# A change to a kernel

A Trainium2 kernel in Tile. Each change is traced through the code before it is run; then its result is given, and at the end why.

## The inputs

From the reference program:

~~~python
D_MODEL = 1024
BATCH = 1
SEQ = 512
DEPTH = 1
HEAD_DIM = 64
N_HEADS = D_MODEL // HEAD_DIM
SWA_Q_HEADS = 3 * N_HEADS // 8
NSA_Q_HEADS = SWA_Q_HEADS
FOX_HEADS = N_HEADS - SWA_Q_HEADS - NSA_Q_HEADS
KV_HEADS = 2
GQA_GROUP = SWA_Q_HEADS // KV_HEADS
Q_BLOCK = 128
SWA_WINDOW = 128
CMP_BLOCK = 32
CMP_STRIDE = 16
SEL_BLOCK = 64
SEL_TOP_N = 8
NSA_WINDOW = 512
SEL_Q_CHUNK = 32
SEL_FORCE = 1.0e4
FORGET_BIAS_INIT = 3.0
N_EXPERTS = 32
TOP_K = 4
D_EXPERT = D_MODEL
SWIGLU_LIMIT = 7.0
SWIGLU_ALPHA = 1.702
MOE_BLOCK = 128
LN_EPS = 1e-5
FOX_W = FOX_HEADS * HEAD_DIM
SWA_QW = SWA_Q_HEADS * HEAD_DIM
NSA_QW = NSA_Q_HEADS * HEAD_DIM
KV_W = KV_HEADS * HEAD_DIM
COL_SIZES = (FOX_W, FOX_W, FOX_W, FOX_HEADS,
             SWA_QW, KV_W, KV_W,
             NSA_QW, KV_W, KV_W, KV_W, KV_W, KV_W, KV_W, 3 * NSA_Q_HEADS)
N_IN_COLS = sum(COL_SIZES)
FOX_F_OFFSET = 3 * FOX_W
kernel_name = "hybrid_fox_swa_nsa_moe_deepnorm"
_drawn_inputs = setup_inputs
def setup_inputs(seed: int = 0) -> dict:
    key = jax.random.key(seed)
    ks = jax.random.split(key, 18)
    beta = (8.0 * DEPTH) ** -0.25
    L, D = DEPTH, D_MODEL
    def nrm(k, shape, scale):
        return scale * jax.random.normal(k, shape, jnp.float32)
    x = nrm(ks[0], (BATCH, SEQ, D), 1.0)
    w_in = nrm(ks[1], (L, D, N_IN_COLS), D ** -0.5)
    b_in = nrm(ks[2], (L, N_IN_COLS), 0.01).at[:, FOX_F_OFFSET:FOX_F_OFFSET + FOX_HEADS].add(FORGET_BIAS_INIT)
    sinks = nrm(ks[3], (L, SWA_Q_HEADS), 0.5)
    cmp_pe = nrm(ks[4], (L, 2, CMP_BLOCK, HEAD_DIM), 0.02)
    cmp_w1 = nrm(ks[5], (L, 2, CMP_BLOCK * HEAD_DIM, HEAD_DIM), (CMP_BLOCK * HEAD_DIM) ** -0.5)
    cmp_w2 = nrm(ks[6], (L, 2, HEAD_DIM, HEAD_DIM), HEAD_DIM ** -0.5)
    w_out = nrm(ks[7], (L, D, D), beta * D ** -0.5)
    ln1_g = 1.0 + nrm(ks[8], (L, D), 0.02)
    ln1_b = nrm(ks[9], (L, D), 0.02)
    router_w = nrm(ks[10], (L, D, N_EXPERTS), D ** -0.5)
    router_b = nrm(ks[11], (L, N_EXPERTS), 0.01)
    w_gate_up = nrm(ks[12], (L, N_EXPERTS, D, 2 * D_EXPERT), D ** -0.5)
    b_gate_up = nrm(ks[13], (L, N_EXPERTS, 2 * D_EXPERT), 0.01)
    w_down = nrm(ks[14], (L, N_EXPERTS, D_EXPERT, D), beta * D_EXPERT ** -0.5)
    b_down = nrm(ks[15], (L, N_EXPERTS, D), 0.01)
    ln2_g = 1.0 + nrm(ks[16], (L, D), 0.02)
    ln2_b = nrm(ks[17], (L, D), 0.02)
    return {"x": x, "w_in": w_in, "b_in": b_in, "sinks": sinks,
            "cmp_pe": cmp_pe, "cmp_w1": cmp_w1, "cmp_w2": cmp_w2, "w_out": w_out,
            "ln1_g": ln1_g, "ln1_b": ln1_b, "router_w": router_w, "router_b": router_b,
            "w_gate_up": w_gate_up, "b_gate_up": b_gate_up, "w_down": w_down,
            "b_down": b_down, "ln2_g": ln2_g, "ln2_b": ln2_b}
def setup_inputs(seed=0):
    import zlib
    import numpy as np
    out = dict(_drawn_inputs(seed))
    spreads = {}
    factors = {'sinks': 4.712,
     'cmp_pe': 8.0,
     'router_b': 3.604,
     'b_gate_up': 8.0,
     'b_down': 8.0,
     'ln2_g': 2.858,
     'ln2_b': 2.874}
    for name, (base, spread) in spreads.items():
        noise = np.random.default_rng([zlib.crc32(name.encode()), seed]).standard_normal(out[name].shape)
        drawn = base * np.exp(spread * noise) if base else spread * noise
        out[name] = jnp.asarray(drawn.astype(out[name].dtype))
    for name, factor in factors.items():
        out[name] = (out[name] * factor).astype(out[name].dtype)
    return out
~~~

## The kernel

This version passes the check below. Parts that the changes do not touch are left out, as marked.

~~~python
from contextlib import ExitStack
import concourse.bass as bass
import concourse.tile as tile
from concourse import mybir
from concourse._compat import with_exitstack
FT = mybir.dt.float32
I32 = mybir.dt.int32
BF = mybir.dt.bfloat16
FR = mybir.dt.float32r
U32 = mybir.dt.uint32
AF = mybir.ActivationFunctionType
OP = mybir.AluOpType
AX = mybir.AxisListType
PSUM = bass.MemoryType.PSUM
DRAM = bass.MemoryType.DRAM
P = 128
S = 512
D = 1024
NT = S // P
HD = 64
NC_CMP = 31
NE = 32
TOPK = 4
SL, NG, NQ = 32, 3, 4
CAP = SL * NG
# ... lines 26 to 32 stand in the diff
BIG = 1.0e30
SLOPES = [2.0 ** (-8.0 * i / 12) for i in range(1, 13)]
SWA_SL = SLOPES[0::2]
NSA_SL = SLOPES[1::2]
QSC = HD ** -0.5
C_FQ, C_FK, C_FV, C_FF = 0, 256, 512, 768
C_SQ, C_SK, C_SV = 772, 1156, 1284
C_NQ, C_NKC, C_NVC, C_NKS, C_NVS, C_NKW, C_NVW, C_NG = 1412, 1796, 1924, 2052, 2180, 2308, 2436, 2564
R_FQ, R_FK, R_SQ, R_SK, R_SV, R_NQ, R_NKC, R_NVC, R_NKS, R_NKW = 0, 2, 4, 7, 8, 9, 12, 13, 14, 16
N_ROWS = 18
def dram_ap(ap, offset, dims):
    return bass.AP(tensor=ap.tensor, offset=ap.offset + offset, ap=dims)
@with_exitstack
def layer(ctx, tc, x, w_in, b_in, sinks, cmp_pe, cmp_w1, cmp_w2, w_out, ln1_g, ln1_b,
          router_w, router_b, w_gate_up, b_gate_up, w_down, b_down, ln2_g, ln2_b, out, dbg=None):
# ... lines 48 to 50 left out
    orow = out.rearrange("b s d -> (b s) d")
    consts = ctx.enter_context(tc.tile_pool(name="consts", bufs=1))
    dpool = ctx.enter_context(tc.tile_pool(name="dpool", bufs=1, space=DRAM))
    x1d = dpool.tile([S * NQ, 256], FT, name="x1d")
    accd = dpool.tile([S * NQ, 256], FT, name="accd")
    chunks = []
    order = []
    for e in range(NE + 1):
        if e < NE:
            order += [("gu", e, k) for k in range(8)]
        if e > 0:
            order += [("dn", e - 1, n) for n in range(4)]
    wt = {}
    state = {"next": 0}
    def fetch(pool, pin=False):
        kind, e, k = order[state["next"]]
        t = pool.tile([P, 2, 1024], FT, name="wring", tag="wring")
# ... lines 68 to 72 left out
        if pin:
            tc.keep_in_program_order(ins)
        wt[order[state["next"]]] = t
        state["next"] += 1
    ident = consts.tile([P, P], FT, name="ident")
    slots = []
    def ring_pool(n):
        p = ctx.enter_context(tc.tile_pool(name=f"ring{len(slots)}", bufs=n, side="left", reuse_waits="tile"))
        slots.extend([p] * n)
    def x1_pool():
        p = ctx.enter_context(tc.tile_pool(name="x1p", bufs=1, side="left", reuse_waits="tile"))
        return (p.tile([P, NT, 1024], FT, name="x1all"), p.tile([G, 2048], BF, name="bpart"),
                p.tile([G, NE], BF, name="bsel"))
    def token_pool():
        p = ctx.enter_context(tc.tile_pool(name="xgp", bufs=1, side="left", reuse_waits="tile"))
        return [p.tile([P, 768], FT, name=f"xg{i}") for i in range(3)]
    def prefetch(n=NE, pin=False):
        for _ in range(min(n, len(slots) - state["next"])):
            fetch(slots[state["next"]], pin)
    routing, x1all, bpart, bsel, xgb = attention(tc, locals())
    moe(ctx, tc, locals())
def attention(tc, env):
    nc = tc.nc
    ident, xrow = env["ident"], env["xrow"]
# ... lines 97 to 99 left out
    left, right, heads = ExitStack(), ExitStack(), ExitStack()
    def pool(stack, name, bufs=1, **kw):
        return stack.enter_context(tc.tile_pool(name=name, bufs=bufs, side="right" if stack in (right, heads) else "left",
                                                reuse_waits="tile", **kw))
# ... lines 104 to 108 left out
    psum = right.enter_context(tc.tile_pool(name="psum", bufs=2, space=PSUM))
    late = ExitStack()
    mix_n = late.enter_context(tc.tile_pool(name="mix_n", bufs=1, side="right", reuse_waits="tile"))
    wp = late.enter_context(tc.tile_pool(name="wp", bufs=3, side="right", reuse_waits="tile"))
    nsa = ExitStack()
    hpool = nsa.enter_context(tc.tile_pool(name="heads", bufs=1, side="right", reuse_waits="tile"))
    nsap = nsa.enter_context(tc.tile_pool(name="nsap", bufs=1, side="right", reuse_waits="tile"))
    proj = ExitStack()
    xp = proj.enter_context(tc.tile_pool(name="xp", bufs=1, side="left"))
    cmp_ = ExitStack()
    cp = cmp_.enter_context(tc.tile_pool(name="cmp", bufs=1, side="left"))
# ... lines 120 to 122 left out
    nc.vector.tensor_scalar(ident, dist[:, S - P:], 0.0, None, op0=OP.is_equal)
    routing = Routing(tc, env["consts"], dist)
    nc.scalar.preload_act_table_set("natural_log_exp_and_others")
    xr = [cp.tile([P, D], FT, name="xr", tag="c4", bufs=6) for _ in range(NT)]
    def load_x(t):
        for h in range(2 if t == 0 else 1):
            cs = slice(h * 512, (h + 1) * 512) if t == 0 else slice(0, D)
            nc.sync.dma_start(xr[t][:, cs], xrow[t * P:(t + 1) * P, cs])
    def load_piece(segs, k0=0, k1=8):
        n = sum(m for _, m in segs)
# ... lines 133 to 139 left out
    def split_piece(piece, eng=nc.gpsimd, pin=False):
# ... lines 141 to 144 left out
        ins = nc.scalar.copy(h[:, :m], raw[:, :m])
        if pin:
            tc.keep_in_program_order(ins)
        eng.tensor_tensor(l[:, :m], raw[:, :m], h[:, :m].bitcast(FT), op=OP.subtract)
# ... lines 149 to 158 left out
    nc.vector.tensor_scalar(tri, dist[:, S - P:], 0.0, BIG, op0=OP.is_lt, op1=OP.mult)
# ... lines 160 to 172 left out
    nc.vector.tensor_scalar(bcm, bc, 0.0, BIG, op0=OP.is_lt, op1=OP.mult)
# ... lines 174 to 176 left out
    for h in range(6):
        nc.vector.tensor_scalar(bcs[:, :, h, :], bc, NSA_SL[h], None, op0=OP.mult)
# ... lines 179 to 183 left out
    for t in range(NT):
        for a in range(2):
            pt = psum.tile([P, S], FT, name="xTp", tag="pj" if a else "pt")
            for k in range(4):
                nc.tensor.transpose(pt[:, k * P:(k + 1) * P], xr[t][:, (4 * a + k) * P:(4 * a + k + 1) * P], ident)
            v = pt.rearrange("p (k q) -> p k q", k=4)
            dst = (slice(None), slice(4 * a, 4 * a + 4), slice(t * P, (t + 1) * P))
            nc.scalar.copy(xh[dst], v)
            nc.vector.tensor_tensor(xl[dst], v, xh[dst].bitcast(FT), op=OP.subtract)
# ... lines 193 to 195 left out
    nc.tensor.transpose(bps[:, :N_ROWS], brow, ident[:N_ROWS, :N_ROWS])
# ... lines 197 to 200 left out
    def proj_t(c0, row):
# ... lines 202 to 206 left out
        for q in ((0, 256), (256, S)) if row == R_NKC else ((0, S),):
            qs = slice(*q)
            for k in range(8):
                for n_, (a, b) in enumerate(((wh, xh), (wh, xl), (wl, xh))):
# ... lines 211 to 213 left out
        nc.scalar.activation(t, ps, AF.Identity, bias=bscl[:, row:row + 1], scale=scl[:, row:row + 1])
        return t
    HALF = [slice(0, HD), slice(HD, P)]
    def query_pair(c0, row, dst0, dst1, eng=nc.vector):
        t = proj_t(c0, row)
        for h, d in enumerate((dst0, dst1)):
            a, b = HALF[h], HALF[1 - h]
            nc.scalar.copy(d[a, :], t[a, :])
            eng.tensor_tensor(d[b, :], t[a, :], d[a, :].bitcast(FT), op=OP.subtract)
    def key_pair(c0, row, dst0, dst1, eng=nc.vector):
        t = proj_t(c0, row)
        for h, (dh, dl) in enumerate((dst0, dst1)):
            a, b = HALF[h], HALF[1 - h]
            nc.scalar.copy(dh[a, :], t[a, :])
            eng.tensor_tensor(dl[a, :], t[a, :], dh[a, :].bitcast(FT), op=OP.subtract)
            nc.scalar.copy(dh[b, :], t[a, :])
            nc.vector.tensor_copy(dl[b, :], dl[a, :].bitcast(FT))
    def proj_v(segs, dst, bias):
        n = sum(m for _, m in segs)
        halves = [split_piece(load_piece(segs, 4 * a, 4 * a + 4)) for a in range(2)]
        for t in range(NT):
            ps = psum.tile([P, S], FT, name="pjv", tag="pj")
            for k in range(8):
                wh, wl = halves[k // 4]
                ts = slice(t * P, (t + 1) * P)
                for n_, (a, b) in enumerate(((xh, wh), (xh, wl), (xl, wh))):
                    nc.tensor.matmul(ps[:, :n], a[:, k, ts], b[:, k % 4, :], start=(k == 0 and n_ == 0),
                                     stop=(k == 7 and n_ == 2))
            nc.vector.tensor_add(dst[:, t, :], ps[:, :n], bias)
    def bias_rows(segs, name):
        n = sum(m for _, m in segs)
# ... lines 245 to 252 left out
    for u, (c0, row) in enumerate(((C_NKC, R_NKC), (C_NVC, R_NVC))):
# ... lines 254 to 256 left out
        w1c.append(w1t)
        x2 = cp.tile([P, 2, S], FT, name="x2", tag="c4", bufs=6)
        nc.vector.tensor_copy(x2[:HD, 0, :], k32[:HD, :])
        nc.scalar.copy(x2[HD:, 0, :S - 1], k32[:HD, 1:])
        nc.vector.tensor_copy(x2[:HD, 1, :], k32[HD:, :])
        nc.scalar.copy(x2[HD:, 1, :S - 1], k32[HD:, 1:])
        xs.append(x2)
# ... lines 264 to 275 left out
    for u in range(2):
        nc.tensor.transpose(pp[:, u * 16:(u + 1) * 16], pe_r[:, u], ident[:16, :16])
# ... lines 278 to 280 left out
    for u in range(2):
        blk = cp.tile([P, 16, 2, NC_CMP], FT, name="blk", tag="c4", bufs=6)
        for h in range(2):
            src = xs[u][:, h]
            wnd = bass.AP(tensor=src.tensor, offset=src.offset, ap=[list(src.ap[0]), [2, 16], [16, NC_CMP]])
            (nc.gpsimd if h else nc.vector).tensor_tensor(blk[:, :, h, :], wnd,
                                                          peT[:, u, :, None].to_broadcast([P, 16, NC_CMP]), op=OP.add)
# ... lines 288 to 296 left out
    nc.scalar.activation(x3, x3, AF.Exp, scale=-2.0 * 0.7978845608028654)
# ... lines 298 to 310 left out
    for h in range(6):
        r = slice(32 * (h % 4), 32 * (h % 4 + 1))
        vp = psum.tile([P, S], FT, name="vp", tag="sc", bufs=3)
# ... lines 314 to 329 left out
    for a, m in ((0, 4), (1, 2)):
        cs = psum.tile([P, S], FT, name="cs", tag="sc", bufs=3)
# ... lines 332 to 337 left out
    for i0 in (0, 2):
        pt = psum.tile([P, 2, 192], FT, name="cpt", tag="pt")
# ... lines 340 to 351 left out
    nc.scalar.activation(cma, cma, AF.Exp, scale=-1.0)
# ... lines 353 to 360 left out
    for i in range(NT):
        pt = psum.tile([P, S], FT, name="pt", tag="pt")
# ... lines 363 to 375 left out
    def soft(ps, n, bias, slope, init, nm, den, pr=None):
# ... lines 377 to 381 left out
    def probs_t(pr, n, r, pool=False, more=None):
# ... lines 383 to 386 left out
        pt = psum.tile([P, S], FT, name="pt", tag="pt")
# ... lines 388 to 440 left out
    mix_fs = late.enter_context(tc.tile_pool(name="mix_fs", bufs=1, side="right", reuse_waits="tile"))
    hpool = pool(heads, "heads")
    fox = ExitStack()
    fp = fox.enter_context(tc.tile_pool(name="fox", bufs=1, side="left", reuse_waits="tile"))
# ... lines 445 to 450 left out
    nc.scalar.activation(z, z, AF.Exp, scale=-1.0)
    nc.scalar.activation(z, z, AF.Ln, bias=1.0)
# ... lines 453 to 471 left out
    part = fp.tile([P, S], BF, name="cpart")
    dec = fp.tile([P, S], BF, name="dec")
    nc.vector.tensor_copy(part, cr)
    nc.gpsimd.tensor_tensor(cr, cr, part, op=OP.subtract)
    nc.vector.tensor_scalar(dec, part, sel[:, 0:1], None, op0=OP.mult)
    for j in (1, 2):
        part = fp.tile([P, S], BF, name="cpart")
# ... lines 479 to 512 left out
    sp = swa.enter_context(tc.tile_pool(name="swa", bufs=1, side="right", reuse_waits="tile"))
# ... lines 514 to 520 left out
    nc.vector.tensor_scalar(bs, bd, float(P), BIG, op0=OP.is_ge, op1=OP.mult)
# ... lines 522 to 527 left out
    pt = psum.tile([P, S], FT, name="pt", tag="pt")
# ... lines 529 to 536 left out
    x1all, bpart, bsel = env["x1_pool"]()
    env["ring_pool"](NA[0])
    outq = []
    def load_out(q):
        cs = slice(q * 256, (q + 1) * 256)
# ... lines 542 to 584 left out
    nc.vector.tensor_reduce(sel, ident[:G, :G].rearrange("p (j e) -> p e j", j=3), AX.X, OP.add)
    nc.vector.tensor_copy(bsel, sel)
    for c in range(4):
        cs = slice(c * 512, (c + 1) * 512)
        r = work.tile([P, S], FT, name="bres", tag="q32", bufs=2)
        for j in range(3):
            nc.sync.dma_start(r[j * NE:(j + 1) * NE, :], env["b_gate_up"][0, :, cs])
        nc.scalar.copy(bpart[:, cs], r[:G, :])
        nc.vector.tensor_tensor(r[:G, :], r[:G, :], bpart[:, cs], op=OP.subtract)
        for j in (1, 2):
            nc.scalar.copy(bpart[j * NE:(j + 1) * NE, cs], r[j * NE:(j + 1) * NE, :])
        j = slice(2 * NE, G)
        nc.vector.tensor_tensor(r[j, :], r[j, :], bpart[j, cs], op=OP.subtract)
        nc.scalar.copy(bpart[j, cs], r[j, :])
    swa.close()
    heads.close()
# ... lines 601 to 603 left out
    def fold():
        gps = psum.tile([P, S], FT, name="gps", tag="sc", bufs=3)
        nc.tensor.transpose(gps[:, :16], gbr, ident[:16, :16])
        nc.vector.tensor_copy(gbT, gps[:, :16].rearrange("p (j k) -> p j k", j=2))
        rps = psum.tile([P, S], FT, name="rps", tag="sc", bufs=3)
        for j in range(2):
            for k in range(8):
                nc.tensor.matmul(rps[:, j * NE:(j + 1) * NE], gbT[:, j, k:k + 1].to_broadcast([P, P]), rw[:, k, :],
# ... lines 612 to 614 left out
        nc.vector.tensor_tensor(rw, rw, gbT[:, 0, :, None].to_broadcast([P, 8, NE]), op=OP.mult)
    lp = psum.tile([P, NT, P], FT, name="lp", tag="ot", bufs=1)
    def turn(t, q):
        pt = psum.tile([P, S], FT, name="pt", tag="pt")
        for k in range(2):
            kk = 2 * q + k
            ins = nc.tensor.transpose(pt[:, k * P:(k + 1) * P], x1all[:, t, kk * P:(kk + 1) * P], ident)
            if q == 3:
                tc.keep_in_program_order(ins)
        x1t = work.tile([P, 2, P], FT, name="x1t", tag="x1t", bufs=2)
        nc.scalar.copy(x1t, pt[:, :256].rearrange("p (k q) -> p k q", k=2))
        for k in range(2):
            nc.tensor.matmul(lp[:, t, :NE], x1t[:, k, :], rw[:, 2 * q + k, :], start=(t == q == k == 0),
                             stop=(q == 3 and k == 1), skip_group_check=True)
    def router(t, rs):
        lg = routing.gd[:, t, :]
        nc.vector.scalar_tensor_tensor(lg, rsum, rs[:, 1:2], rb, op0=OP.mult, op1=OP.add)
        nc.vector.scalar_tensor_tensor(lg, lp[:, t, :NE], rs[:, 0:1], lg, op0=OP.mult, op1=OP.add)
        routing.pick(small, t, lg)
    picked = []
    def select(t):
        if t == 0:
            picked.extend(psum.tile([P, 4, CAP], FT, name="sel", tag="sc", bufs=3) for _ in range(2))
        for k in range(8):
            tc.keep_in_program_order(
                nc.tensor.matmul(picked[k // 4][:, k % 4, :], x1all[:, t, k * P:(k + 1) * P], routing.oh0[:, t, :],
                                 start=(t == 0 and k % 4 == 0), stop=(t == NT - 1), skip_group_check=True))
    def first_rows(xt):
        for k in range(8):
            nc.scalar.activation(xt[:, k % 2::2, SL * (k // 2):SL * (k // 2 + 1)],
                                 picked[k // 4][:, k % 4, :].rearrange("p (g s) -> p g s", g=NG), AF.Identity,
                                 scale=gbT[:, 0, k:k + 1], bias=gbT[:, 1, k:k + 1])
    def scaled(t, gb):
        for a in range(2):
            v = x1all[:, t, a * S:(a + 1) * S]
            eng = nc.gpsimd if NORM1[t][a] == "p" else nc.vector
            eng.tensor_tensor(v, v, gb[:, 0, a * S:(a + 1) * S], op=OP.mult)
            eng.tensor_tensor(v, v, gb[:, 1, a * S:(a + 1) * S], op=OP.add)
        nc.scalar.dma_start(env["x1d"].rearrange("(s c) d -> s (c d)", c=NQ)[t * P:(t + 1) * P, :], x1all[:, t, :])
    mix = {5 + c: (mnh, mnl, c) for c in range(3)}
    mix.update({c: (mfh, mfl, c) for c in range(5)})
    st = rsm.tile([P, NT, 4, 6], FT, name="bnst")
    def product(q, t, rows, first, last, ps, parts):
        ts = slice(t * P, (t + 1) * P)
        for r in rows:
            mh, ml, c = mix[r]
            wh, wl = parts[r // 4]
            for n_, (a, b) in enumerate(((mh, wh), (mh, wl), (ml, wh))):
                ins = nc.tensor.matmul(ps, a[:, c, ts], b[:, r % 4, :], start=(first and r == rows[0] and n_ == 0),
                                       stop=(last and r == rows[-1] and n_ == 2), skip_group_check=True)
                if q == 3:
                    tc.keep_in_program_order(ins)
    def residual(q, t, ps):
        cs = slice(q * 256, (q + 1) * 256)
        nc.vector.scalar_tensor_tensor(x1all[:, t, cs], x1all[:, t, cs], ALPHA, ps, op0=OP.mult, op1=OP.add)
        nc.vector.bn_stats(st[:, t, q, :], x1all[:, t, cs])
    def close(t):
        turn(t, 3)
        mv = small.tile([P, 2], FT, name="mv", tag="mv")
        nc.vector.bn_aggr(mv, st[:, t])
        rs = small.tile([P, 2], FT, name="rs", tag="rs")
        nc.scalar.activation(rs[:, 0:1], mv[:, 1:2], AF.Ln, bias=routing.eps)
        nc.scalar.activation(rs[:, 0:1], rs[:, 0:1], AF.Exp, scale=-0.5)
        nc.vector.scalar_tensor_tensor(rs[:, 1:2], mv[:, 0:1], -1.0, rs[:, 0:1], op0=OP.mult, op1=OP.mult)
        router(t, rs)
        for a in range(2):
            v = x1all[:, t, a * S:(a + 1) * S]
            nc.scalar.activation(v, v, AF.Identity, bias=rs[:, 1:2], scale=rs[:, 0:1])
    fold()
    for q in range(4):
        parts = [split_piece(outq.pop(0)) for _ in range(2)]
# ... lines 686 to 689 left out
        if q < 3:
            pss = [psum.tile([P, 2, 256], FT, name="op", tag="pj") for _ in range(2)]
            halves = ([5, 6, 7, 4], [0, 1, 2, 3]) if q == 0 else ([4, 5, 6, 7], [0, 1, 2, 3])
            for n_, rows in enumerate(halves):
# ... lines 694 to 698 left out
        else:
            for t in range(NT):
# ... lines 701 to 703 left out
                if t == NT - 1:
                    late.close()
                    xgb = env["token_pool"]()
                    env["ring_pool"](NA[2])
                    gb = env["slots"][-1].tile([P, 2, D], FT, name="gb", tag="wring")
                    for j, src in enumerate((env["ln1_g"], env["ln1_b"])):
                        nc.sync.dma_start(gb[:, j], dram_ap(src, 0, [[0, P], [1, D]]))
                    env["prefetch"](NA[2] - 1, True)
                if t > 1:
                    routing.place(work, psum, t - 2)
                if t > 0:
                    close(t - 1)
            close(NT - 1)
            select(0)
            routing.place(work, psum, 2)
            select(1)
            routing.place(work, psum, 3)
            select(2)
            select(3)
            first_rows(xgb[0].rearrange("p (a q) -> p a q", a=6))
            routing.gates_of(rsm, work)
            for t in range(NT):
                scaled(t, gb)
    right.close()
    return routing, x1all, bpart, bsel, xgb
class Routing:
    def __init__(self, tc, pool, dist):
# ... lines 731 to 733 left out
        self.msk = pool.tile([P, NT, NE], BF, name="msk")
        self.pos = pool.tile([P, NE, NT], FT, name="pos")
        self.val = pool.tile([P, NE, NT, 5], BF, name="val")
# ... lines 737 to 742 left out
        self.us = pool.tile([P, P], BF, name="us")
        nc.vector.tensor_scalar(self.us, dist[:, S - P:], 0.0, None, op0=OP.is_lt)
        self.mhalf = pool.tile([P, 1], FT, name="mhalf")
        nc.gpsimd.memset(self.mhalf, -0.5)
        self.eps = pool.tile([P, 1], FT, name="eps")
        nc.gpsimd.memset(self.eps, EPS)
        self.on = pool.tile([P, P], BF, name="on")
        nc.gpsimd.memset(self.on, 1.0)
        self.slot = pool.tile([P, NG * P], BF, name="slot")
        nc.gpsimd.iota(self.slot, pattern=[[SL, NG], [0, NQ], [1, SL]], base=0, channel_multiplier=0, **kw)
# ... lines 753 to 758 left out
        nc.vector.tensor_reduce(self.cm, cf[:, 1:4], AX.X, OP.add)
        nc.vector.tensor_scalar(self.cm, self.cm, -float(NQ), None, op0=OP.add)
        self.big = pool.tile([P, 1], FT, name="big")
        nc.vector.tensor_scalar(self.big, pio, float(NQ * S), self.cm, op0=OP.add, op1=OP.subtract)
    def pick(self, small, t, lg):
# ... lines 764 to 769 left out
        nc.vector.tensor_tensor(oh, self.ie[:, :, None].to_broadcast([P, NE, TOPK]),
                                i8[:, None, :TOPK].to_broadcast([P, NE, TOPK]), op=OP.is_equal)
        nc.vector.tensor_reduce(self.msk[:, t, :], oh, AX.X, OP.max)
    def place(self, work, psum, t):
        nc, msk = self.nc, self.msk
# ... lines 775 to 777 left out
        for u in range(t + 1):
            self.tc.keep_in_program_order(
                nc.tensor.matmul(pp[:, :NE], self.us if u == t else self.on, msk[:, u, :], start=(u == 0), stop=(u == t)))
        nc.scalar.copy(self.pos[:, :, t], pp[:, :NE])
        nc.vector.scalar_tensor_tensor(self.oh0[:, t, :].rearrange("p (g s) -> p g s", g=NG),
                                       self.slot.rearrange("p (g c s) -> p g c s", g=NG, c=NQ)[:, :, 0, :],
                                       self.pos[:, 0, t:t + 1], msk[:, t, 0:1][:, :, None].to_broadcast([P, NG, SL]),
                                       op0=OP.is_equal, op1=OP.mult)
        nc.scalar.activation(self.val[:, :, t, 1], msk[:, t, :], AF.Copy, scale=float(512 * t))
    def gates_of(self, pool, work):
        nc, gd = self.nc, self.gd
        gs = pool.tile([P, NT], FT, name="gs")
        nc.vector.tensor_scalar(gs, self.v8[:, :, 0], -1.0, None, op0=OP.mult)
        for t in range(NT):
            nc.scalar.activation(gd[:, t, :], gd[:, t, :], AF.Exp, bias=gs[:, t:t + 1])
        r1 = work.tile([P, NT * NE], FT, name="r1", tag="q32", bufs=2).rearrange("p (t e) -> p t e", t=NT)
        part = [self.val[:, :, :, j].rearrange("p e t -> p t e") for j in (0, 2, 3, 4)]
        nc.vector.tensor_scalar(part[0], self.msk, self.tokp, None, op0=OP.mult)
        nc.vector.tensor_tensor(gd, gd, self.msk, op=OP.mult)
        nc.vector.tensor_reduce(gs, gd, AX.X, OP.add)
        nc.vector.reciprocal(gs, gs)
        nc.vector.tensor_tensor(gd, gd, gs[:, :, None].to_broadcast([P, NT, NE]), op=OP.mult)
        nc.vector.tensor_copy(part[1], gd)
        nc.vector.tensor_tensor(r1, gd, part[1], op=OP.subtract)
        nc.vector.tensor_copy(part[2], r1)
        nc.vector.tensor_tensor(part[3], r1, part[2], op=OP.subtract)
    def places(self, a, pos, pin=False):
        n = pos.shape[1]
        ins = self.nc.vector.tensor_tensor(a, self.slot[:, None, :].to_broadcast([P, n, NG * P]),
                                           pos[:, :, None].to_broadcast([P, n, NG * P]), op=OP.is_equal)
        if pin:
            self.tc.keep_in_program_order(ins)
        return a
    def listed(self, ip, o, a, val):
        for g in range(NG):
# ... lines 813 to 815 left out
    def rows(self, pool, v, n, ix):
        nc = self.nc
        inv = pool.tile([P, n, NG], FT, name="inv", tag="inv")
        nc.vector.tensor_scalar(inv, v[:, :, :, 0], 0.0, self.big, op0=OP.is_equal, op1=OP.mult)
        nc.vector.scalar_tensor_tensor(inv, v[:, :, :, 0], self.cm, inv, op0=OP.add, op1=OP.add)
        nc.vector.tensor_add(ix, inv, v[:, :, :, 1])
    def gates(self, pool, v, n, gw):
        g = pool.tile([P, n, NG], FT, name="gsum", tag="inv")
        self.nc.vector.tensor_add(g, v[:, :, :, 4], v[:, :, :, 3])
        self.nc.vector.tensor_add(gw, g, v[:, :, :, 2])
def moe(ctx, tc, env):
    nc = tc.nc
    ident, routing, x1all = env["ident"], env["routing"], env["x1all"]
    x1d, accd, fetch, order, wt, state = (env[k] for k in ("x1d", "accd", "fetch", "order", "wt", "state"))
    slots, orow, bpart, bsel = env["slots"], env["orow"], env["bpart"], env["bsel"]
    b_gate_up, b_down, xgb = env["b_gate_up"], env["b_down"], env["xgb"]
# ... lines 832 to 839 stand in the diff
    def fetch_next(pin=False):
        if state["next"] < len(order):
            fetch(slots[state["next"] % nring], pin)
    def loads():
        bd = [mk.tile([P, 6, P], FT, name="bd", tag="at").rearrange("p a b -> p (a b)") for _ in range(2)]
        for hf in range(2):
            for t in range(NT):
                tc.keep_in_program_order(nc.sync.dma_start(bd[hf][t * NE:(t + 1) * NE, :512],
                                                           b_down[0, :, hf * 512:(hf + 1) * 512]))
        return bd
    def start_sum(bd):
        gt = rt.tile([P, P], FT, name="gt")
        gp = pst.tile([P, 512], FT, name="gp", tag="tr")
        nc.tensor.transpose(gp[:, :P], routing.gd.rearrange("p t e -> p (t e)"), ident)
        nc.vector.tensor_copy(gt, gp[:, :P])
        for t in range(NT):
            r = slice(t * NE, (t + 1) * NE)
            for hf in range(2):
                sl = slice(hf * 512, (hf + 1) * 512)
                ps = pst.tile([P, 512], FT, name="ip", tag="tr")
                nc.tensor.matmul(ps, gt[r, :], bd[hf][r, :512], start=True, stop=True)
                nc.vector.scalar_tensor_tensor(x1all[:, t, sl], x1all[:, t, sl], ALPHA, ps, op0=OP.mult, op1=OP.add)
            nc.gpsimd.dma_start(accd.rearrange("(s c) d -> s (c d)", c=NQ)[t * P:(t + 1) * P, :], x1all[:, t, :])
    nbi = rt.tile([P, NE + 1], I32, name="nbi")
    thr = rt.tile([P, NE], I32, name="thr")
    def count():
        cnt = rt.tile([P, NE], FT, name="cnt")
        cp = pst.tile([P, 512], FT, name="cp", tag="tr")
        for t in range(NT):
            nc.tensor.matmul(cp[:, :NE], routing.on, routing.msk[:, t, :], start=(t == 0), stop=(t == NT - 1))
        nc.vector.tensor_copy(cnt, cp[:, :NE])
        nbf = rt.tile([P, NE + 1], FT, name="nbf")
        nc.vector.tensor_scalar(nbf[:, :NE], cnt, float(CAP), None, op0=OP.is_gt)
        cge = rt.tile([P, NE], FT, name="cge")
# ... lines 874 to 878 left out
        nc.vector.tensor_scalar(thr, cnt, float(2 * SL), None, op0=OP.is_gt)
    bases = [0, 1] + list(range(2, NE, 2))
    ixs, gwt = {}, {}
    def plan(e0):
        n = next((b for b in bases if b > e0), NE) - e0
        ip = pst.tile([P, 512], FT, name="ixp", tag="tr")
        for e in range(n):
            a = mk.tile([P, NT, NG * P], BF, name="places", tag="places")
            routing.places(a, routing.pos[:, e0 + e], pin=e0 == 1)
            routing.listed(ip, e * 5 * NG, lambda t: a[:, t], routing.val[:, e0 + e])
        v = mk.tile([P, n, NG, 5], FT, name="ixv", tag="ixv")
        nc.vector.tensor_copy(v, ip[:, :n * 5 * NG].rearrange("p (e g v) -> p e g v", g=NG, v=5))
        ix = rt.tile([P, n, NG], I32, name="ix", tag="ix", bufs=3)
        gw = rt.tile([P, n, NG], FT, name="gw", tag="gw", bufs=3)
        routing.rows(msm, v, n, ix)
        routing.gates(msm, v, n, gw)
        for e in range(n):
            ixs[e0 + e] = [ix[:, e, g:g + 1] for g in range(NG)]
            gwt[e0 + e] = [gw[:, e, g:g + 1] for g in range(NG)]
    for i in (1, 2):
        nc.gpsimd.memset(xgb[i], 0.0)
    def gather(ix, i):
        xg = xgb[i % 3]
        for g in range(NG):
            nc.gpsimd.indirect_dma_start(out=xg[:, g * 256:(g + 1) * 256], out_offset=None, in_=x1d,
                                         in_offset=bass.IndirectOffsetOnAxis(ap=ix[g], axis=0),
                                         bounds_check=NQ * S - 1, oob_is_err=False)
        return xg
    def transposed(src, tag, bufs):
        dst = mk.tile([P, 6, P], FT, name=tag, tag=tag, bufs=bufs)
        for a, n in ((0, 4), (4, 2)):
            pt = pst.tile([P, 512], FT, name="tp", tag="tr")
            for u in range(n):
                tc.keep_in_program_order(
                    nc.tensor.transpose(pt[:, u * P:(u + 1) * P], src[:, (a + u) * P:(a + u + 1) * P], ident))
            nc.scalar.copy(dst[:, a:a + n], pt[:, :n * P].rearrange("p (u q) -> p u q", q=P))
        return dst
    def listed(xt, k, g):
        return xt[:, 2 * g + k % 2, SL * (k // 2):SL * (k // 2 + 1)]
# ... lines 918 to 920 left out
    def groups(more, full, part):
        full()
        if more is None:
            part()
        else:
            with tc.If(more > 0):
                part()
    def gate_up(xt, weights, pick, more=None, between={}):
        ps = gups
        def column_tiles(lhs, w, start, stop, gs):
            for g in gs:
                for c in range(NQ):
                    nc.tensor.matmul(ps[SL * c:SL * (c + 1), g, :], lhs(g), w[:, c * 512:(c + 1) * 512], start=start,
                                     stop=stop)
        def rows(w, k, gs):
            if k == 0:
                column_tiles(lambda g: pick.to_broadcast([G, SL]), bpart, True, False, gs)
            column_tiles(lambda g: listed(xt, k, g), w, False, k == 7, gs)
        step = 1 if more is None else 2
        for k0 in range(0, 8, step):
            ws = {}
            def full():
                for k in range(k0, k0 + step):
                    ws[k] = weights(k).rearrange("p a c -> p (a c)")
                    rows(ws[k], k, range(2))
            groups(more, full, lambda: [rows(w, k, range(2, NG)) for k, w in ws.items()])
            between.get(k0 + step - 1, lambda: None)()
        return ps
    def act(ps):
        v = ps.rearrange("p g (f u) -> p g f u", u=2)
        ga = mk.tile([P, 3, 256], FT, name="ga", tag="ga", bufs=1)
        nc.vector.tensor_scalar(ga, v[:, :, :, 0], 7.0, None, op0=OP.min)
        up = mk.tile([P, 3, 256], FT, name="up", tag="up", bufs=1)
        nc.vector.tensor_scalar(up, v[:, :, :, 1], 7.0, -7.0, op0=OP.min, op1=OP.max)
        sg = mk.tile([P, 3, 256], FT, name="sg", tag="sg", bufs=1)
        nc.scalar.activation(sg, ga, AF.Sigmoid, scale=1.702)
# ... lines 957 to 963 stand in the diff
                for g in gs:
                    for c in range(NQ):
                        nc.tensor.matmul(ya[SL * c:SL * (c + 1), g, :], listed(at, k, g),
                                         w[:, k % 2, c * 256:(c + 1) * 256], start=(k == 0 and g % 2 == 0),
                                         stop=(k == 7), skip_group_check=True)
        for k0 in (0, 4):
            ws = {}
            def full():
                for k in (k0, k0 + 2):
# ... lines 973 to 987 stand in the diff
            w = wt.pop((kind, e, k))
            fetch_next()
# ... lines 990 to 995 stand in the diff
        xgs[e] = gather(ixs[e], e)
    start = loads()
    hid = act(gate_up(xgb[0].rearrange("p (a q) -> p a q", a=6), ring("gu", 0), bsel[:, 0:1], None,
                      {3: lambda: begin(1), 5: lambda: plan(0), 6: lambda: (start_sum(start), count()), 7: lambda: (fetch_next(), begin(2))}))
    xt = transposed(xgs.pop(1), "xt", 1)
    more = {}
    for e in range(1, NE + 1):
        if e < NE:
            at = []
            if e + 2 < NE:
# ... lines 1006 to 1020 stand in the diff
    extra = ctx.enter_context(tc.tile_pool(name="more", bufs=2))
    w_gate_up, w_down = env["w_gate_up"], env["w_down"]
    wm = [slots[-1].tile([P, 2, 1024], FT, name=f"wm{k}", tag="wring") for k in range(4)]
    why = "a count of blocks, at most ceil(S / CAP)"
    nmax = -(-S // CAP) - 1
    some = nc.values_load(nbi[0:1, NE:NE + 1], min_val=0, max_val=nmax, skip_runtime_bounds_check_because=why)
    with tc.If(some > 0):
        with tc.For_i(0, NE) as e:
            pick = extra.tile([G, 1], BF, name="pick", bufs=1)
            nc.vector.tensor_copy(pick, bsel[:, bass.ds(e, 1)])
            col = extra.tile([P, NT], FT, name="col", bufs=1)
            cval = extra.tile([P, NT, 5], BF, name="cval", bufs=1)
            nc.vector.tensor_copy(col[:, None, :], routing.pos[:, bass.ds(e, 1), :])
            nc.vector.tensor_copy(cval[:, None], routing.val[:, bass.ds(e, 1), :, :])
            nb = nc.values_load(nbi[0:1, bass.ds(e, 1)], min_val=0, max_val=nmax,
                                skip_runtime_bounds_check_because=why)
            with tc.For_i(0, nb):
                nc.vector.tensor_scalar(col, col, -float(CAP), None, op0=OP.add)
                ip = pst.tile([P, 512], FT, name="ixp", tag="tr")
                a = mk.tile([P, NT, NG * P], BF, name="places", tag="places")
                routing.places(a, col)
                routing.listed(ip, 0, lambda t: a[:, t], cval)
                v = extra.tile([P, 1, NG, 5], FT, name="vm", bufs=1)
                nc.vector.tensor_copy(v, ip[:, :5 * NG].rearrange("p (e g v) -> p e g v", g=NG, v=5))
                ix = extra.tile([P, 1, NG], I32, name="ixm", bufs=1)
                gw = extra.tile([P, 1, NG], FT, name="gwm", bufs=1)
                routing.rows(msm, v, 1, ix)
                routing.gates(msm, v, 1, gw)
                ixg = [ix[:, 0, g:g + 1] for g in range(NG)]
                def stream(src, view):
                    def get(k):
                        t = wm[k % 4]
                        nc.sync.dma_start(t, view(src, k))
                        return t
                    return get
                def gu_view(w, k):
                    return w[0, bass.ds(e, 1), k * P:(k + 1) * P, :].rearrange("o p (a c) -> (o p) a c", a=2)
                def dn_view(w, k):
                    return w[0, bass.ds(e, 1), k * 256:(k + 1) * 256, :].rearrange("o (a p) c -> p (o a) c", p=P)
                xg = gather(ixg, 0)
                hm = act(gate_up(transposed(xg, "xt", 1), stream(w_gate_up, gu_view), pick))
                down(transposed(hm, "at", 2), stream(w_down, dn_view), ixg, [gw[:, 0, g:g + 1] for g in range(NG)])
# ... lines 1063 to 1094 stand in the diff
def kernel(**inputs):
    import numpy as _np
    import concourse.bacc as _bacc
    import concourse.tile as _tile
    from concourse import mybir as _mybir
    from concourse.bass_utils import run_bass_kernel_spmd as _run
    nc = _bacc.Bacc("TRN2", target_bir_lowering=False, num_devices=1)
    arrays, args = {}, []
    for name in _INS:
        a = _np.ascontiguousarray(inputs[name])
        arrays[f"in_{name}_dram"] = a
        args.append(nc.dram_tensor(f"in_{name}_dram", a.shape, _mybir.dt.from_np(a.dtype), kind="ExternalInput").ap())
    for i, (shape, dtype) in enumerate(_OUTS):
        dt = _mybir.dt.from_np(_np.dtype(dtype))
        args.append(nc.dram_tensor(f"out_{i}_dram", shape, dt, kind="ExternalOutput").ap())
# ... lines 1110 to 1113 left out
~~~

## The check

Each version is built for the chip and then run in the instruction-level simulator with its race detector on. The run must end, and the outputs must be finite and agree with the reference within bounds. A version can fail by a data race, a semaphore race, a deadlock, NaN or inf, wrong values, a read of memory that it has not written, or a refusal by the build. The simulator fills memory that was never written with NaN and refuses most reads of bytes that still belong to an earlier tile. Tile gives a tile its slot at its first write; tiles of one tag take their slots in the order in which the code first writes them, while other ready work may be reordered; a deadlock over slots is found when the kernel is built.

## Change 1, to the kernel above

~~~diff
--- before.py
+++ after.py
@@ -26,7 +26,6 @@
 G = 3 * NE
 NA = (7, 6, 5)
 NORM1 = ["pp", "vv", "pv", "vv"]
-NORM2 = ["vp", "vp", "mv", "vv"]
 PRN, PTN = 6, 3
 ALPHA = 2.0 ** 0.25
 EPS = 1e-5
@@ -832,8 +831,9 @@
     rt = ctx.enter_context(tc.tile_pool(name="rt", bufs=1, side="right", reuse_waits="tile"))
     mk = ctx.enter_context(tc.tile_pool(name="mk", bufs=2, side="right", reuse_waits="tile"))
     msm = ctx.enter_context(tc.tile_pool(name="msm", bufs=4, side="right", reuse_waits="tile"))
-    psg = ctx.enter_context(tc.tile_pool(name="psg", bufs=1, space=PSUM))
-    pst = ctx.enter_context(tc.tile_pool(name="pst", bufs=3, space=PSUM))
+    banks = ExitStack()
+    psg = banks.enter_context(tc.tile_pool(name="psg", bufs=1, space=PSUM, reuse_waits="tile"))
+    pst = banks.enter_context(tc.tile_pool(name="pst", bufs=3, space=PSUM, reuse_waits="tile"))
     nring = len(slots)
     gups = psg.tile([P, NG, 512], FT, name="gu")
     yaps = psg.tile([P, NQ, 256], FT, name="ya")
@@ -957,7 +957,7 @@
         nc.vector.tensor_mul(ga, ga, sg)
         nc.vector.scalar_tensor_tensor(ga, up, 1.0, ga, op0=OP.add, op1=OP.mult)
         return ga.rearrange("p g f -> p (g f)")
-    def down(at, weights, ix, gw, more=None):
+    def down(at, weights, ix, gw, more=None, y=None):
         ya = yaps
         def rows(w, k0, gs):
             for k in (k0, k0 + 1):
@@ -973,15 +973,19 @@
                     ws[k] = weights(k // 2)
                     rows(ws[k], k, range(2))
             groups(more, full, lambda: [rows(w, k, range(2, NG)) for k, w in ws.items()])
-        y = mk.tile([P, 768], FT, name="y", tag="y", bufs=1)
+        kept = y is not None
+        if not kept:
+            y = mk.tile([P, 768], FT, name="y", tag="y", bufs=1)
         sc = []
         for g in range(NG):
             cs = slice(g * 256, (g + 1) * 256)
             nc.scalar.activation(y[:, cs], ya[:, g, :], AF.Copy, scale=gw[g])
+            if kept:
+                continue
             sc.append(nc.gpsimd.indirect_dma_start(out=accd, out_offset=bass.IndirectOffsetOnAxis(ap=ix[g], axis=0),
                                                    in_=y[:, cs], in_offset=None, bounds_check=NQ * S - 1,
                                                    oob_is_err=False, compute_op=OP.add))
-        for a, b in ((0, 1), (0, 2), (1, 2)):
+        for a, b in () if kept else ((0, 1), (0, 2), (1, 2)):
             tc.declare_no_dep(sc[b].ins, sc[a].ins, reason="a token is in an expert's list once")
     def ring(kind, e):
         def get(k):
@@ -990,6 +994,24 @@
             return w
         return get
     xgs = {}
+    who = xgb[(NE - 3) % 3].bitcast(BF)[:, :NT * P].rearrange("p (t q) -> p t q", t=NT)
+    spread, ylast = [], []
+    def last_places():
+        a = mk.tile([P, NT, NG * P], BF, name="places", tag="places")
+        routing.places(a, routing.pos[:, NE - 1])
+        for t in range(NT):
+            nc.vector.tensor_tensor(who[:, t], ident, routing.msk[:, t, NE - 1:].to_broadcast([P, P]), op=OP.mult)
+        w = slots[len(order) % nring + 1].tile([P, 2, 1024], FT, name="spread", tag="wring")
+        w = w.rearrange("p a c -> p (a c)")[:, :NG * NT * P].rearrange("p (g t q) -> p g t q", g=NG, t=NT)
+        for g in range(NG):
+            pt = pst.tile([P, 512], FT, name="tp", tag="tr")
+            for t in range(NT):
+                tc.keep_in_program_order(nc.tensor.matmul(pt[:, t * P:(t + 1) * P], a[:, t, g * P:(g + 1) * P], who[:, t],
+                                                          start=True, stop=True))
+            nc.scalar.copy(w[:, g], pt.rearrange("p (t q) -> p t q", t=NT))
+        spread.append(w)
+        y = slots[len(order) % nring + 2].tile([P, 2, 1024], FT, name="ylast", tag="wring")
+        ylast.append(y.rearrange("p a c -> p (a c)")[:, :768])
     def begin(e):
         if e in bases:
             plan(e)
@@ -1006,15 +1028,16 @@
                 begin(e + 2)
             more[e] = third(e)
             ps = gate_up(xt, ring("gu", e), bsel[:, e:e + 1], more[e],
-                         {3: lambda: at.append(transposed(hid, "at", 2))})
+                         {3: lambda: at.append(transposed(hid, "at", 2)),
+                          5: lambda: last_places() if e == NE - 1 else None})
             if e + 1 < NE:
                 xt = transposed(xgs.pop(e + 1), "xt", 1)
         else:
             at = [transposed(hid, "at", 2)]
-        down(at[0], ring("dn", e - 1), ixs[e - 1], gwt[e - 1], more.pop(e - 1, None))
+        down(at[0], ring("dn", e - 1), ixs[e - 1], gwt[e - 1], more.pop(e - 1, None), ylast[0] if e == NE else None)
         if e < NE:
             hid = act(ps)
-    gb = slots[0].tile([P, 2, D], FT, name="gb2", tag="wring")
+    gb = slots[len(order) % nring].tile([P, 2, D], FT, name="gb2", tag="wring")
     for j, src in enumerate((env["ln2_g"], env["ln2_b"])):
         tc.keep_in_program_order(nc.sync.dma_start(gb[:, j], dram_ap(src, 0, [[0, P], [1, D]])))
     g2, b2 = gb[:, 0], gb[:, 1]
@@ -1063,32 +1086,47 @@
     av = accd.rearrange("(s c) d -> s (c d)", c=NQ)
     for t in range(NT):
         nc.sync.dma_start(x1all[:, t, :], av[t * P:(t + 1) * P, :])
-    norms = []
+    banks.close()
+    psf = ctx.enter_context(tc.tile_pool(name="psf", bufs=1, space=PSUM, reuse_waits="tile"))
+    pair = [psf.tile([P, NQ, 512], FT, name=f"sums{a}") for a in range(2)]
+    sums = [pair[t // 2][:, :, t % 2 * 256:(t % 2 + 1) * 256] for t in range(NT)]
+    st = msm.tile([P, NQ, 6], FT, name="bnst", bufs=1)
+    part = msm.tile([P, NT, 2, 2], FT, name="part", bufs=1)
+    mv = msm.tile([P, NT, 2], FT, name="mv", bufs=1)
+    x1q = x1all.rearrange("p t (c d) -> p t c d", c=NQ)
+    g2, b2 = (v.rearrange("p (c d) -> p c d", c=NQ) for v in (g2, b2))
     for t in range(NT):
-        x1 = x1all[:, t, :]
-        mv = msm.tile([P, 2], FT, name="mv", tag="mv")
-        st = msm.tile([P, 2, 6], FT, name="bnst", tag="bnst")
+        for g in range(NG):
+            for c in range(NQ):
+                r = slice(SL * c, SL * (c + 1))
+                nc.tensor.matmul(sums[t][:, c, :], spread[0][r, g, t, :], ylast[0][r, g * 256:(g + 1) * 256],
+                                 start=(g == t % 2 == 0), stop=False, skip_group_check=True)
+        for c in range(NQ):
+            nc.tensor.matmul(sums[t][:, c, :], ident, x1q[:, t, c, :], start=False, stop=True, skip_group_check=True)
+        if t == 0:
+            for c in range(NQ):
+                nc.vector.bn_stats(st[:, c, :], sums[t][:, c, :])
+            nc.vector.bn_aggr(mv[:, 0], st)
+            nc.vector.tensor_scalar(mv[:, 0, 1:2], mv[:, 0, 1:2], EPS, None, op0=OP.add)
+        else:
+            for a in range(2):
+                h = slice(2 * a, 2 * a + 2)
+                nc.scalar.activation(x1q[:, t, h], sums[t][:, h], AF.Copy, scale=1.0 / D,
+                                     accum_out=part[:, t, 0, a:a + 1])
+                nc.scalar.activation(x1q[:, t, h], sums[t][:, h], AF.Square, scale=D ** -0.5,
+                                     accum_out=part[:, t, 1, a:a + 1])
+            nc.vector.tensor_tensor(mv[:, t, :], part[:, t, :, 0], part[:, t, :, 1], op=OP.add)
+            neg = msm.tile([P, 1], FT, name="neg", tag="neg")
+            nc.vector.scalar_tensor_tensor(neg, mv[:, t, 0:1], mv[:, t, 0:1], mv[:, t, 1:2], op0=OP.mult,
+                                           op1=OP.subtract)
+            nc.vector.tensor_scalar(mv[:, t, 1:2], neg, -1.0, EPS, op0=OP.mult, op1=OP.add)
+        nc.gpsimd.tensor_tensor(mv[:, t, 1:2], mv[:, t, 1:2], routing.mhalf, op=OP.pow)
         for a in range(2):
-            nc.vector.bn_stats(st[:, a, :], x1[:, a * 512:(a + 1) * 512])
-        nc.vector.bn_aggr(mv, st)
-        rs = msm.tile([P, 2], FT, name="rs", tag="rs")
-        nc.vector.tensor_scalar(rs[:, 0:1], mv[:, 1:2], EPS, None, op0=OP.add)
-        nc.gpsimd.tensor_tensor(rs[:, 0:1], rs[:, 0:1], routing.mhalf, op=OP.pow)
-        if "v" * 2 != NORM2[t]:
-            nc.vector.scalar_tensor_tensor(rs[:, 1:2], mv[:, 0:1], -1.0, rs[:, 0:1], op0=OP.mult, op1=OP.mult)
-        norms.append((mv, rs))
-    for t, (mv, rs) in enumerate(norms):
-        for a in range(2):
-            cs = slice(a * 512, (a + 1) * 512)
-            v = x1all[:, t, cs]
-            if NORM2[t][a] == "v":
-                nc.vector.scalar_tensor_tensor(v, v, mv[:, 0:1], g2[:, cs], op0=OP.subtract, op1=OP.mult)
-                nc.vector.scalar_tensor_tensor(v, v, rs[:, 0:1], b2[:, cs], op0=OP.mult, op1=OP.add)
-            else:
-                nc.scalar.activation(v, v, AF.Identity, bias=rs[:, 1:2], scale=rs[:, 0:1])
-                (nc.vector if NORM2[t][a] == "m" else nc.gpsimd).tensor_tensor(v, v, g2[:, cs], op=OP.mult)
-                nc.gpsimd.tensor_tensor(v, v, b2[:, cs], op=OP.add)
-            nc.sync.dma_start(orow[t * P:(t + 1) * P, cs], v)
+            h = slice(2 * a, 2 * a + 2)
+            v = x1q[:, t, h]
+            nc.vector.scalar_tensor_tensor(v, sums[t][:, h], mv[:, t, 0:1], g2[:, h], op0=OP.subtract, op1=OP.mult)
+            nc.vector.scalar_tensor_tensor(v, v, mv[:, t, 1:2], b2[:, h], op0=OP.mult, op1=OP.add)
+            nc.sync.dma_start(orow[t * P:(t + 1) * P, a * S:(a + 1) * S], x1all[:, t, a * S:(a + 1) * S])
 _INS = ['x', 'w_in', 'b_in', 'sinks', 'cmp_pe', 'cmp_w1', 'cmp_w2', 'w_out', 'ln1_g', 'ln1_b', 'router_w',
         'router_b', 'w_gate_up', 'b_gate_up', 'w_down', 'b_down', 'ln2_g', 'ln2_b']
 _OUTS = [((1, 512, 1024), 'float32')]
~~~

### Trace

1. Hunks in order.
- `NORM2` is removed; its only uses were in the removed tail.
- `psg` and `pst` move into `banks` with `reuse_waits="tile"`.
- `down` gains `y`, a kept output with no scatter.
- `who` is a bf16 view of `xgb[2]`. `last_places` uses tag `places`, a `tr` bank and two `wring` tiles.
- The e = 31 gate_up gets a callback at 5, and the last `down` gets `ylast[0]`.
- `gb` moves from `slots[0]` to `slots[len(order) % nring]`.
- The tail closes `banks`, opens `psf` with two four-bank tiles, sums by matmul, and normalises from PSUM.

2. Bank budget. Before closing, `gups` takes 3 x 2 KiB (3 banks), `yaps` takes 4 x 256 x 4 B = 4 KiB (2 banks) and `pst` takes 3, which makes 8. Each `pair` tile is 4 x 512 x 4 B = 8 KiB, or 4 banks, so two of them need all 8. `banks.close()` comes after the overflow loop, and no later printed line names `pst`, `gups` or `yaps`. The space is free when `psf` opens, and its tiles wait for the releases of the old ones. Those last accessors are `act` for `gups`, the Copy activations for `yaps`, and evacuation copies for `tr`.

3. Ring rotation. nring = 7 + 6 + 5 = 18. The order holds 256 + 128 = 384 entries, and 384 % 18 = 6. So `gb` uses slots[6] (first ring), `spread` slots[7] and `ylast` slots[8] (both second ring, 6 buffers). Are all fetches issued before `spread` enters the ring? Prefetch stops at 17 and one extra `fetch_next` runs in the first gate_up, so consuming tile i has fetched up to i + 18. Fetch 383 is issued at i = 365. gu of e = 31 is 368..375, so nothing more is fetched by then.

4. Which tiles are displaced? The second ring holds 367..372. `spread`, written first, takes the slot of 367, the last dn(29) tile, used in the e = 30 trip. `ylast` is first written in the last `down` and takes the slot of 368, gu(31) k = 0, whose uses, conditional group included, ended at k0 = 0. `gb` takes the slot of 366, also dn(29). First writes follow the code order, so no wait on a later instruction arises. `wm` stays in the third ring.

5. Does the callback fire? For e = 31 `more` is `third(e)`; if it is a register value, step = 2 and the keys reached are 1, 3, 5, 7. With None every k is reached. Key 5 is met on either path, outside the `tc.If`. It therefore runs before `ylast[0]` is read at e = 32.

6. Is `who` free? Gathers use `xgb[i % 3]`: 29 goes to 2, 30 to 0, 31 to 1. Expert 29 was transposed before the e = 29 gate_up. No later gather targets `xgb[2]`; the overflow loop gathers into 0. 512 bf16 elements are 1024 B of a 3072 B row. The write follows the transposes by the tracked dependency on the same tile.

7. Contents of `spread`. `slot` is 32g + s, repeated for c. `places` sets a[token, t, 128g + 32c + s] = 1 where pos equals 32g + s, without a mask, so unselected tokens match too. `who[:, t]` is identity times the mask of expert 31. The product is out[32c + s, q] = a[q]·msk[q], so unselected tokens vanish. Four matmuls with start=True share one bank; each is a complete group, and clearing written-bits leaves data intact. The copy writes [P, 4, 128] for each g, which covers all 1536 columns.

8. Kept output. Row 32c + s of `y[:, g]` holds quarter c of slot 32g + s. All three g are written, so 768 columns have data. If the third group was skipped, `ya[:, 2]` holds an earlier expert's finite sums (the first `down` passes more=None). Are these harmless? With no more than 64 tokens, the slots from 64 up have gate 0 and `spread` 0, so the term is zero. Positions from 96 up go through the overflow loop into `accd`. Leaving `sc` empty pairs with the empty loop `() if kept`.

9. Sum matmuls, t = 0. K rows r = 32c..32c+31 of `spread[0]` and `ylast[0]` start on the same partition, at 0, 32, 64 or 96. Output [128, 256] goes to bank c of `pair[0]`. The Trainium skill's PSUM page warns that different row tiles writing one bank collide. Here row tile c writes only bank c, and the `ident` matmul that follows uses all rows, so it overlaps row tile c in the array; matmuls complete in program order. No two distinct row tiles meet in a bank.

10. Start flags. `g == t % 2 == 0` is true for g = 0 and even t. t = 0 clears bank c and writes columns 0..255. t = 1 has no start: columns 256..511 have clear bits, so g = 0 overwrites and g = 1, 2 and ident add. t = 2 starts afresh in `pair[1]`, and t = 3 is like t = 1. Could t = 1 move ahead of the clear at t = 0? Its bank is read by the VectorE reads of `sums[0]`, earlier in the code; same-bank accesses by two engines within a tensor are serialised, and those reads need the t = 0 sums. The same edges keep PE off the bank during reads.

11. The quantity summed. `x1all` is reloaded from `accd`, with column c·256 + d matching `x1q[:, t, c]`. `ident` times it restores it, and `spread` transposed times `ylast` adds expert 31. The scatters that remain are 0..30 and overflow, ordered before the load by the DRAM tile, as the load lines are unchanged. Operands are fp32.

12. Statistics. t = 0 uses four bn_stats of 256 and bn_aggr over [4, 6], then adds EPS. For t = 1..3, Copy with scale 1/D accumulates a half mean, and Square with D^-0.5 accumulates a half of E[x²]. `part[:, t, :, 0] + part[:, t, :, 1]` gives (mean, E[x²]). neg = mean² − E[x²], and times −1 plus EPS gives var + EPS, then pow −0.5. Does `accum_out` need an initial value in `part`? The tables page describes it as the sum of the instruction's results along the free dimension, so it is an output; the builder's precise treatment is not printed. That stays as a small risk. Dumping to `x1q` follows the ident matmul's read and is overwritten by the final normalisation.

13. Operand legality. Each final `scalar_tensor_tensor` has one PSUM input and `g2` in SBUF; the second has only SBUF inputs, starting at partition 0. GpSimd touches only `mv` and `mhalf`, both SBUF. Shapes are [P, 2, 256] throughout. The DMA stores 512 columns of `x1all` after both operations. The new small tiles, tens of bytes each, hardly change the space.

14. Pinned order. The new PE matmuls wait for `a`, `who` and a `tr` bank. These come from VectorE work and earlier evacuations, none of which depends on a later pinned PE instruction. No cycle shows.

15. Weighing. No fault was followed to a failure. The riskiest new access is the sharing of a bank by t and t + 1 without a start on the odd one; `start=(g == t % 2 == 0)` with the same-bank ordering closes it. What remains is builder behaviour: pool reuse in PSUM and the accumulator output. The forecast is that the version should pass.

Verdict before the run: it passes the check (chance of passing: 85 in 100).

### Result

The version passed the check. It also gave the right result on a Trainium2 chip.

## Why change 1 passed

A near version failed with a data race:

~~~text
PsumBankConflict: PSUM bank conflict (core 0): PE WRITE(gu_3864) and the earlier PE WRITE(gu_3864) both use PSUM bank 0, partitions 0-31, and nothing orders them: the earlier instruction is PE instruction #9033 and engine PE is only synchronized with PE instructions through #9032. PSUM collision: two Tensor Engine matmuls from different row tiles (stationary operands at SBUF partitions 0 and 32, tiling mode 32x128) write the same PSUM bank quadrant (partitions 0-127 and 0-127) without ordering. The PE array runs different row tiles of one tiling mode concurrently; on trn2 this is NRT error 1004 (PSUM_COLLISION) at 4 or more fp32 columns per matmul and silently wrong sums at 1-2 columns.
[cut]
~~~

From that version to this one (the hunks that bear on the fault; 3 others are left out):

~~~diff
--- before.py
+++ after.py
@@ -832,6 +832,7 @@
     mk = ctx.enter_context(tc.tile_pool(name="mk", bufs=2, side="right", reuse_waits="tile"))
     msm = ctx.enter_context(tc.tile_pool(name="msm", bufs=4, side="right", reuse_waits="tile"))
-    psg = ctx.enter_context(tc.tile_pool(name="psg", bufs=1, space=PSUM))
-    pst = ctx.enter_context(tc.tile_pool(name="pst", bufs=3, space=PSUM))
+    banks = ExitStack()
+    psg = banks.enter_context(tc.tile_pool(name="psg", bufs=1, space=PSUM, reuse_waits="tile"))
+    pst = banks.enter_context(tc.tile_pool(name="pst", bufs=3, space=PSUM, reuse_waits="tile"))
     nring = len(slots)
     gups = psg.tile([P, NG, 512], FT, name="gu")
@@ -1085,30 +1087,33 @@
     for t in range(NT):
         nc.sync.dma_start(x1all[:, t, :], av[t * P:(t + 1) * P, :])
-    tr = [pst.tile([P, 512], FT, name="tr", tag="tr") for _ in range(3)]
-    sums = [gups[:, 0, :], gups[:, 1, :], gups[:, 2, :], *tr] + \
-        [yaps[:, 2 * a:2 * a + 2].rearrange("p c q -> p (c q)") for a in range(2)]
-    st = msm.tile([P, 2, 6], FT, name="bnst", tag="bnst")
+    banks.close()
+    psf = ctx.enter_context(tc.tile_pool(name="psf", bufs=1, space=PSUM, reuse_waits="tile"))
+    pair = [psf.tile([P, NQ, 512], FT, name=f"sums{a}") for a in range(2)]
+    sums = [pair[t // 2][:, :, t % 2 * 256:(t % 2 + 1) * 256] for t in range(NT)]
+    st = msm.tile([P, NQ, 6], FT, name="bnst", bufs=1)
     part = msm.tile([P, NT, 2, 2], FT, name="part", bufs=1)
     mv = msm.tile([P, NT, 2], FT, name="mv", bufs=1)
+    x1q = x1all.rearrange("p t (c d) -> p t c d", c=NQ)
+    g2, b2 = (v.rearrange("p (c d) -> p c d", c=NQ) for v in (g2, b2))
     for t in range(NT):
         for g in range(NG):
             for c in range(NQ):
                 r = slice(SL * c, SL * (c + 1))
-                nc.tensor.matmul(sums[2 * t + c // 2][:, c % 2 * 256:(c % 2 + 1) * 256], spread[0][r, g, t, :],
-                                 ylast[0][r, g * 256:(g + 1) * 256], start=(g == 0 and c % 2 == 0), stop=False,
-                                 skip_group_check=True)
-        for a in range(2):
-            nc.tensor.matmul(sums[2 * t + a], ident, x1all[:, t, a * S:(a + 1) * S], start=False, stop=True,
-                             skip_group_check=True)
+                nc.tensor.matmul(sums[t][:, c, :], spread[0][r, g, t, :], ylast[0][r, g * 256:(g + 1) * 256],
+                                 start=(g == t % 2 == 0), stop=False, skip_group_check=True)
+        for c in range(NQ):
+            nc.tensor.matmul(sums[t][:, c, :], ident, x1q[:, t, c, :], start=False, stop=True, skip_group_check=True)
         if t == 0:
-            for a in range(2):
-                nc.vector.bn_stats(st[:, a, :], sums[a])
+            for c in range(NQ):
+                nc.vector.bn_stats(st[:, c, :], sums[t][:, c, :])
             nc.vector.bn_aggr(mv[:, 0], st)
             nc.vector.tensor_scalar(mv[:, 0, 1:2], mv[:, 0, 1:2], EPS, None, op0=OP.add)
         else:
             for a in range(2):
-                v = x1all[:, t, a * S:(a + 1) * S]
-                nc.scalar.activation(v, sums[2 * t + a], AF.Copy, scale=1.0 / D, accum_out=part[:, t, 0, a:a + 1])
-                nc.scalar.activation(v, sums[2 * t + a], AF.Square, scale=D ** -0.5, accum_out=part[:, t, 1, a:a + 1])
+                h = slice(2 * a, 2 * a + 2)
+                nc.scalar.activation(x1q[:, t, h], sums[t][:, h], AF.Copy, scale=1.0 / D,
+                                     accum_out=part[:, t, 0, a:a + 1])
+                nc.scalar.activation(x1q[:, t, h], sums[t][:, h], AF.Square, scale=D ** -0.5,
+                                     accum_out=part[:, t, 1, a:a + 1])
             nc.vector.tensor_tensor(mv[:, t, :], part[:, t, :, 0], part[:, t, :, 1], op=OP.add)
             neg = msm.tile([P, 1], FT, name="neg", tag="neg")
~~~

The easiest place to break is the run of K = 32 matmuls in the tail. `spread[0][r, g, t, :]` starts at partition 0, 32, 64 or 96 as c goes 0 to 3, so the four are different row tiles. The Trainium skill's PSUM page says that two TensorE writes from different row tiles of one tiling mode into one bank and quadrant collide, and that software must keep them apart.

The near version wrote `sums[2 * t + c // 2][:, c % 2 * 256:(c % 2 + 1) * 256]`. There c = 0 and c = 1 shared `gups[:, 0, :]`, one 2 KiB bank. The message names `gu_3864`, bank 0, stationary operands at partitions 0 and 32, which is likely the pair at t = 0, g = 0.

In the passing version `pair` holds two [P, 4, 512] fp32 tiles, and `sums[t][:, c, :]` puts row tile c in bank c of its tile for every g and for both t of the pair. The two t share a bank only through the same row tile, with a full-height `ident` matmul between them. Two such tiles need all eight banks, which `banks.close()` frees. `start=(g == t % 2 == 0)` clears each bank only for even t, so the odd t's columns are overwritten on first touch.

The trace in hindsight. The forecast was right. Step 9 decided it: row tile c writes only bank c, the very property the near version lacked. Recounted: 7 + 6 + 5 = 18, 384 % 18 = 6, gu(31) at 368 to 375, fetch 383 at i = 365, `who` 1024 of 3072 bytes. Step 15 named the shared start flag as riskiest, while the near run failed on row tiles, which step 9 had already closed. Step 12 left open how the builder treats `accum_out`, and step 15 the reuse of PSUM pools; the simulator accepts both here, and the chip's right result agrees. Step 5's `third(e)` stands on left-out lines, but both of its cases were traced.

To carry over. When short-K matmuls take their stationary operand from several 32-partition slices, list the PSUM bank that each slice's output falls in. No bank and quadrant should receive two different row tiles of one tiling mode without an ordering between them, even at disjoint columns.
